# Two-layer conditioned network mixing gated recurrence, sparse attention and state-space blocks

A Trainium2 kernel in Tile, and a series of changes to it. Each change is traced through the code, then its result is given.

The kernel runs two layers over 512 tokens of width 1024, held feature-major in the eight `X` tiles, with feed-forward blocks and a `mixer` whose gates and shifts come from a conditioning vector. Projections split both operands into F32R high and low parts and accumulate three products in PSUM. In `mixer`, `zipped` interleaves the Python generators `dsa`, `hgrn`, `queries`, `conv` and `gates` by always advancing the one with the smallest key, and `ssd` follows in a call of its own; this fixes only the order in which instructions are written. Tile derives the semaphores from the recorded reads and writes, and hands out the slots of each tag in first-write order. The "H" tiles `hh` and `hl` carry the normalised input that `fm` and `tm_group` read.

## The inputs

The reference program's inputs, by name, type and shape:

~~~text
x: float32 [1, 512, 1024]
c: float32 [1, 1024]
w_ada: float32 [2, 1024, 9216]
b_ada: float32 [2, 9216]
norm_g: float32 [2, 3, 1024]
w_ffn_gu: float32 [2, 2, 1024, 5632]
w_ffn_down: float32 [2, 2, 2816, 1024]
w_in: float32 [2, 1024, 3536]
w_out: float32 [2, 1024, 1024]
lb_logits: float32 [2, 256]
hg_norm_g: float32 [2, 256]
idx_k_norm_g: float32 [2, 64]
idx_k_norm_b: float32 [2, 64]
conv_w: float32 [2, 4, 1024]
conv_b: float32 [2, 1024]
dt_bias: float32 [2, 8]
a_log: float32 [2, 8]
d_skip: float32 [2, 8]
ssm_norm_g: float32 [2, 512]
final_norm_g: float32 [1024]
~~~

## The kernel

This version passes the check below. Parts that the changes do not touch are left out, as marked.

~~~python
import math
from contextlib import ExitStack
import numpy as np
import concourse.bacc as bacc
import concourse.bass as bass
import concourse.tile as tile
from concourse import mybir
from concourse.bass_utils import run_bass_kernel_spmd
F32 = mybir.dt.float32
F32R = mybir.dt.float32r
U8 = mybir.dt.uint8
AF = mybir.ActivationFunctionType
OP = mybir.AluOpType
AX = mybir.AxisListType
P = 128
D = 1024
S = 512
NF = D // P
NB = S // P
DEPTH = 2
DFF = 2816
NJ = DFF // P
EPS = 1e-6
NEG = -1e30
GONE = -3e38
TOPK = 128
IH = 8
AH = 4
SH = 8
WAHEAD = 3000
SEQ = "xwxwxwxxxxx"
WE = (1, 0, 0, 1)
KR = (3, 4)
NA = 8
ZD, ZH, ZQ, ZC, ZG = (0.18, 0.44), (0.0, 0.94), (0.02, 0.44), (0.05, 0.76), (0.82, 0.87)
SLOTS = {"H": 16, "A": 12, "B": 16, "C": 16}
WBUF = 3
NU = 18
DSPLIT = ((0, 6), (6, 11))
LEVELS = (64, 32, 16, 8, 4, 2, 1)
C_UP, C_LOW, C_NEG, C_COSF, C_SINF, C_COST, C_SINT, C_END = 0, 128, 256, 384, 896, 1408, 1536, 1664
V_BADA, V_NG, V_HGG, V_SSG, V_CW, V_CB, V_DS, V_END = 0, 72, 96, 98, 102, 134, 142, 146
R_KG, R_KB, R_DTB, R_ALOG, R_END = 0, 64, 128, 136, 144
def body(nc, tc, A):
    ctx = ExitStack()
    with ctx:
        pool = lambda name, bufs, **kw: ctx.enter_context(tc.tile_pool(name=name, bufs=bufs, **kw))
        cp = pool("consts", 1)
        wp = pool("weights", 4)
        ap = pool("acts", 1)
        sp = pool("small", 2)
        pm = pool("psmm", 3, space=bass.MemoryType.PSUM)
        pq = pool("pssm", 2, space=bass.MemoryType.PSUM)
        V, ACT, PE, GP = nc.vector, nc.scalar, nc.tensor, nc.gpsimd
        def act(tag, name, dt=F32, shape=(P, S)):
            return ap.tile(list(shape), dt, name=name, tag="act" + tag, bufs=SLOTS[tag])
        def mm(name, shape=(P, S)):
            return pm.tile(list(shape), F32, name=name, tag="mm")
        def sm(name, shape=(P, S)):
            return pq.tile(list(shape), F32, name=name, tag="sm", bufs=3)
        def hm(name, shape=(P, S)):
            return pq.tile(list(shape), F32, name=name, tag="hm", bufs=2)
        def blk(b):
            return slice(b * P, (b + 1) * P)
        with tc.high_priority(0):
            ident = cp.tile([P, P], F32, name="ident")
            nc.sync.dma_start(ident, A["ident"])
            cT = cp.tile([P, NF], F32, name="cT")
            nc.sync.dma_start(cT, A["cT"])
            vec = [cp.tile([P, V_END], F32, name=f"vec{l}") for l in range(DEPTH)]
            nc.sync.dma_start(vec[0], A["vecs"][0])
            X = []
            for f in range(NF):
                t = cp.tile([P, S], F32, name=f"x{f}")
                nc.sync.dma_start(t, A["xT"][:, f, :])
                X.append(t)
        cst = cp.tile([P, C_END], F32, name="cst")
        upm = cst[:, C_UP:C_UP + P]
        lowm = cst[:, C_LOW:C_LOW + P]
        negm = cst[:, C_NEG:C_NEG + P]
        cosF = cst[:, C_COSF:C_COSF + S]
        sinF = cst[:, C_SINF:C_SINF + S]
        cosT = cst[:, C_COST:C_COST + P].rearrange("p (b i) -> p b i", b=NB)
        sinT = cst[:, C_SINT:C_SINT + P].rearrange("p (b i) -> p b i", b=NB)
        fng = cp.tile([P, NF], F32, name="fng")
        masks = cp.tile([P, len(LEVELS), NB * 64], U8, name="masks")
        lbl = cp.tile([P, DEPTH, 2], F32, name="lbl")
        rows = [cp.tile([P, R_END], F32, name=f"rows{l}") for l in range(DEPTH)]
        def late_constants():
            nc.sync.dma_start(cst, A["cst"])
            nc.sync.dma_start(vec[1], A["vecs"][1])
            nc.sync.dma_start(fng, A["fng"])
            nc.sync.dma_start(lbl, A["lbl"])
            for l in range(DEPTH):
                nc.sync.dma_start(rows[l], A["rows"][l])
        ones = cp.tile([P, P], F32, name="ones")
        V.memset(ones, 1.0)
        mhalf = cp.tile([P, 16], F32, name="mhalf")
        V.memset(mhalf, -0.5)
        cond = cp.tile([P, NF], F32, name="cond")
        with tc.high_priority(0):
            ACT.activation(cond, cT, AF.Silu)
            crow = cp.tile([P, 2, S], F32, name="crow")
            for h in range(2):
# ... lines 105 to 108 left out
        lbs = cp.tile([P, DEPTH, 2, 2], F32, name="lbs")
        def lower_bounds():
            w = cp.tile([P, 4, 2], F32, name="lbw")
            e0, e1, t0 = w[:, 0], w[:, 1], w[:, 2]
            V.tensor_tensor(t0, lbl[:, 0], lbl[:, 1], op=OP.max)
            V.tensor_tensor(e0, lbl[:, 0], t0, op=OP.subtract)
            V.tensor_tensor(e1, lbl[:, 1], t0, op=OP.subtract)
# ... lines 116 to 125 left out
        mod = [cp.tile([P, NU, 4], F32, name=f"mod{l}") for l in range(DEPTH)]
        gsc = [cp.tile([P, 3, NF], F32, name=f"gsc{l}") for l in range(DEPTH)]
        gate_of = lambda l, i, f: mod[l][:, i * 6 + 4 + f // 4, f % 4:f % 4 + 1]
        shift_of = lambda l, i, f: mod[l][:, i * 6 + f // 2, 2 * (f % 2) + 1:2 * (f % 2) + 2]
        def ada(l, u, first=False):
            part = sp.tile([P, 4, 2], F32, name="adap", bufs=3)
            for q in range(8):
# ... lines 133 to 139 left out
                if first and q % 4 == 3:
                    ada_fin(l, u, part, (c - 1, c + 1))
                    yield
            if not first:
                ada_fin(l, u, part, (0, 4))
        def ada_fin(l, u, part, cs):
# ... lines 146 to 157 left out
        def ada_side(items):
            for it in items:
                if it:
                    for _ in ada(*it):
                        pass
                yield
        HS = S // 2
        half = lambda th: slice(th * HS, (th + 1) * HS)
        ssq_t = {}
        def sumsq(f, eng=GP):
            if f == 0:
                ssq_t["t"] = act("A" if eng is V else "C", "ssq")
                ACT.activation(ssq_t["t"], X[f], AF.Square)
                return
            sq = act("A" if eng is V else "C", "sq")
            ACT.activation(sq, X[f], AF.Square)
            (eng if f < NF - 1 else V).tensor_add(ssq_t["t"], ssq_t["t"], sq)
        def update(f, ps, gate, nxt, done):
            V.scalar_tensor_tensor(X[f], ps, gate, X[f], op0=OP.mult, op1=OP.add)
            if done:
                sumsq(f)
            if nxt:
                xsplit(*nxt, f)
        def rstd(bs, tag):
            n = len(bs)
            ps = tag("msps", (P, n))
            for i, b in enumerate(bs):
                PE.matmul(ps[:, i:i + 1], ssq_t["t"][:, blk(b)], ones[:, 0:1], start=True, stop=True)
            rs = sp.tile([P, n], F32, name="rs")
            V.tensor_scalar(rs, ps, 1.0 / D, EPS, op0=OP.mult, op1=OP.add)
            GP.tensor_tensor(rs, rs, mhalf[:, :n], op=OP.pow)
            return rs
        def spread_rows(rs, tag):
            n = rs.shape[-1]
            rb = tag("rsb", (P, n * P))
            for i in range(n):
                PE.transpose(rb[:, blk(i)], rs[:, i:i + 1].to_broadcast([P, P]), ident)
            return rb
        def first_tiles():
            hh = [act("H", "hhi", F32R) for f in range(NF)]
            hl = [act("H", "hlo", F32R) for f in range(NF)]
            return hh, hl
        ahead = []
        def xsplit(l, i, f):
            hi, lo = act("H", "xhi", F32R), act("H", "xlo", F32R)
            g = gsc[l][:, i, f:f + 1]
            ACT.activation(hi, X[f], AF.Copy, scale=g)
            V.scalar_tensor_tensor(lo, X[f], g, hi.bitcast(F32), op0=OP.mult, op1=OP.subtract)
            ahead.append((hi, lo))
        def lead(l, i, ws, ps):
            ts = []
            with tc.high_priority(WAHEAD):
                for wh, wl, raw in ws:
                    t = act("A", "shw", shape=(P, P))
                    V.tensor_scalar(t, raw[:, blk(0)], shift_of(l, i, 0), None, op0=OP.mult)
                    for q in range(1, NF):
# ... lines 214 to 228 left out
            sb = sp.tile([P, 2], F32, name="sb")
# ... lines 230 to 245 left out
        def weights(src, n, keep=False):
            with tc.high_priority(max(0, min(WAHEAD, tc.cur_priority - floor[0]))):
                raw = wp.tile([P, n], F32, name="wraw", tag="wraw")
                nc.sync.dma_start(raw, src)
                hi = wp.tile([P, n], F32R, name="whi", tag="whi", bufs=WBUF)
                lo = wp.tile([P, n], F32R, name="wlo", tag="wlo", bufs=WBUF)
                ACT.activation(hi, raw, AF.Copy)
                V.tensor_sub(lo, raw, hi.bitcast(F32))
            return (hi, lo, raw) if keep else (hi, lo)
        def mm3(ps, wh, wl, xh, xl, first, last):
            PE.matmul(ps, wh, xh, start=first, stop=False)
            PE.matmul(ps, wh, xl, start=False, stop=False)
            PE.matmul(ps, wl, xh, start=False, stop=last)
        floor = [0, None]
        def begin(pre):
            with tc.high_priority(0):
# ... lines 262 to 267 left out
                W = {}
                def product(k, j):
                    b = blk(k % 4)
                    for (wh, wl), ps in zip(W[j], pre[j]):
                        mm3(ps, wh[k // 4][:, b], wl[k // 4][:, b], hh[k], hl[k], k == 0, k == NF - 1)
# ... lines 273 to 294 left out
        def first_weights(src, eng, big):
            raw = wp.tile([P, 1024], F32, name="wraw", tag="wraw")
            nc.sync.dma_start(raw, src)
            hi, lo = [], []
            if big:
                h = wp.tile([P, 1024], F32R, name="whi", tag="whi", bufs=WBUF)
                t = wp.tile([P, 1024], F32R, name="wlo", tag="wlo", bufs=WBUF)
# ... lines 302 to 309 left out
        def ffn(l, w, side, nxt):
# ... lines 311 to 318 left out
            for hf in range(2):
                ah, al = [], []
                for jj in range(n):
# ... lines 322 to 346 left out
                    if l == 0 and i == 0 and j == 0:
                        with tc.issue_after(floor[1]):
                            late_constants()
                    next(side, None)
                for f in range(NF):
                    pd = mm("pd")
                    ws = [weights(A["wdn"][l, w, hf, f, :, j0 * P:j1 * P], (j1 - j0) * P) for j0, j1 in DSPLIT]
                    for (wh, wl), (j0, j1) in zip(ws, DSPLIT):
                        for j in range(j0, j1):
                            mm3(pd, wh[:, blk(j - j0)], wl[:, blk(j - j0)], ah[j], al[j], j == 0, j == n - 1)
                    update(f, pd, gate_of(l, i, f), nxt if hf else None, hf)
                    next(side, None)
        def bc(t, n, m):
            return t[:, :, None].to_broadcast([P, n, m])
        def mixer(l, nxt):
            iqp = [mm("pf") for _ in range(2)]
            hh, hl, sb, rb = lead(l, 1, [weights(A["winF"][l, 2 + c], 1024, True) for c in range(2)], iqp)
            vc, rw = vec[l], rows[l]
            def fm(c):
                wh, wl = weights(A["winF"][l, c], 1024)
                ps = mm("pf")
                for k in range(NF):
                    mm3(ps, wh[:, blk(k)], wl[:, blk(k)], hh[k], hl[k], k == 0, k == NF - 1)
                return ps
            def tm_group(name, n, kc):
                pp = [mm("pt", (P, 2, n)) for _ in range(2)]
                ps = [pp[b // 2][:, b % 2] for b in range(NB)]
                ws = [weights(A[name][l, q], kc * n) for q in range(NF // kc)]
                for kk in range(NF):
                    wh, wl = ws[kk // kc]
                    k = kk % kc
                    wk = slice(k * n, (k + 1) * n)
                    for b in range(NB):
                        o = ps[b]
                        first = kk == 0 and b % 2 == 0
                        last = kk == NF - 1 and b % 2 == 1
                        g = dict(skip_group_check=True)
                        PE.matmul(o, hh[kk][:, blk(b)], wh[:, wk], start=first, stop=False, **g)
                        PE.matmul(o, hl[kk][:, blk(b)], wh[:, wk], start=False, stop=False, **g)
                        PE.matmul(o, hh[kk][:, blk(b)], wl[:, wk], start=False, stop=last, **g)
                return ps
            def rope_fm(ps, c=None):
                raw = act("A", "rraw")
                if c is None:
                    ACT.activation(raw, ps, AF.Copy)
                else:
# ... lines 393 to 402 left out
            iqr = [rope_fm(iqp[c], c) for c in range(2)]
            kx = act("A", "kx", shape=(P, 2, NB, 64))
            av = sp.tile([P, NB, 64], F32, name="av", bufs=1)
            iw = sp.tile([P, NB, IH], F32, name="iw", bufs=1)
            dtr = sp.tile([P, NB, SH], F32, name="dtr", bufs=1)
# ... lines 408 to 415 left out
            mean = sp.tile([P, NB], F32, name="lnm")
# ... lines 417 to 419 left out
            lsq = sp.tile([P, NB, 64], F32, name="lsq", bufs=1)
            ACT.activation(lsq, ik, AF.Square)
            var = sp.tile([P, NB], F32, name="lnv")
# ... lines 423 to 428 left out
            t1 = sp.tile([P, NB, 32], F32, name="rt1")
            kT = []
            for w in (1, 0):
                kr = act("A", "kr", shape=(P, NB, 2, 64))
                x1, x2 = kx[:, w, :, 0:32], kx[:, w, :, 32:64]
                o1, o2 = kr[:, :, 0, 0:32], kr[:, :, 0, 32:64]
# ... lines 435 to 450 left out
            def topk():
                for j in range(1, NB):
                    n = (j + 1) * P
                    acc = act("A", "iacc")
                    for h in range(IH):
                        pl = sm("ipl")
                        ph = slice((h % 2) * 64, (h % 2) * 64 + 64)
                        PE.matmul(pl[:, :n], iqr[h // 2][ph, blk(j)], ikT[ph, :n], start=True, stop=True)
                        rl = act("A", "irl")
                        ACT.activation(rl[:, :n], pl[:, :n], AF.Relu)
                        w = iw[:, j, h:h + 1]
                        if h == 0:
                            V.tensor_scalar(acc[:, :n], rl[:, :n], w, None, op0=OP.mult)
                        else:
                            V.scalar_tensor_tensor(acc[:, :n], rl[:, :n], w, acc[:, :n], op0=OP.mult, op1=OP.add)
                    V.tensor_tensor(acc[:, blk(j)], acc[:, blk(j)], negm, op=OP.add)
                    selb[j] = acc
                yield
                for j in range(1, NB):
                    n = (j + 1) * P
                    acc = selb[j]
                    m8 = sp.tile([P, 8], F32, name="m8")
                    for r in range(TOPK // 8):
                        V.max(m8, acc[:, :n])
                        V.match_replace(acc[:, :n], m8, acc[:, :n], GONE)
                        if r % 4 == 3:
                            yield
                    V.tensor_scalar(acc[:, :n], acc[:, :n], -2e38, NEG, op0=OP.is_gt, op1=OP.mult)
                    V.tensor_tensor(acc[:, blk(j)], acc[:, blk(j)], negm, op=OP.min)
            Yhg = [None, None]
            xbc, sg, sz = [], [], []
            aqr = []
            def queries():
                for c in range(2):
                    aqr.append(rope_fm(fm(c)))
                    yield
            def conv():
                for f in range(NF):
                    ps = fm(10 + f)
                    raw, t = act("C", "xraw"), act("C", "xbc")
                    cw = lambda i: vc[:, V_CW + i * 8 + f:V_CW + i * 8 + f + 1]
                    ACT.activation(raw, ps, AF.Copy)
                    ACT.activation(t, raw, AF.Identity, scale=cw(3), bias=vc[:, V_CB + f:V_CB + f + 1])
                    for s_ in range(1, 4):
                        V.scalar_tensor_tensor(t[:, s_:], raw[:, :S - s_], cw(3 - s_), t[:, s_:],
                                               op0=OP.mult, op1=OP.add)
                    ACT.activation(t, t, AF.Silu)
                    xbc.append(t)
                    yield
            def gates():
                pG = tm_group("winG", 256, 4)
                sg[:] = [act("C", "sg", shape=(P, 2, 256)) for _ in range(2)]
                for b in range(NB):
                    ACT.activation(sg[b // 2][:, b % 2], pG[b], AF.Silu)
                yield
                sz[:] = [act("C", "sz") for _ in range(NB)]
                for half in range(2):
                    pC = tm_group(f"winC{half}", 256, 4)
                    for b in range(NB):
                        ACT.activation(sz[b][:, half * 256:half * 256 + 256], pC[b], AF.Silu)
                    yield
            vv = []
            def hgrn():
                pH = tm_group("winV", 256, 4)
                vv[:] = [act("B", "vv", shape=(P, 2, 256)) for _ in range(2)]
                for b in range(NB):
                    ACT.activation(vv[b // 2][:, b % 2], pH[b], AF.Copy)
                yield
                kf, lf = [], []
                for f in range(2):
# ... lines 521 to 525 left out
                    V.tensor_scalar(l_, l_, ub, lbs[:, l, 0, f:f + 1], op0=OP.mult, op1=OP.add)
                    V.tensor_scalar(l_, l_, 1e-30, None, op0=OP.max)
                    ACT.activation(k_, k_, AF.Copy, scale=ub)
                    kf.append(k_)
                    lf.append(l_)
                for f in range(2):
                    ACT.activation(lf[f], lf[f], AF.Ln)
                yield
                q = []
                for f in range(2):
# ... lines 536 to 540 left out
                for f in range(2):
# ... lines 542 to 544 left out
                    bf.append(u)
                Asc = [[act("B", "asc", shape=(P, NB, P)) for _ in range(2)] for _ in range(2)]
                for par in range(2):
                    for f in range(2):
# ... lines 549 to 552 left out
                        V.tensor_tensor(Asc[par][f], ps, ident[:, None, :].to_broadcast([P, NB, P]), op=OP.mult)
                yield
                for li, m in enumerate(LEVELS):
                    g = S // (2 * m)
# ... lines 557 to 568 left out
                    for par in range(2):
                        ph = slice(par * 64, par * 64 + 64)
                        for f in range(2):
# ... lines 572 to 575 left out
                            V.copy_predicated(v4(Asc[par][f].rearrange("p b t -> p (b t)"))[:, :, 1],
                                              masks[:, li].rearrange("p (g m) -> p g m", m=m), v4(ps)[:, :, 1])
                    yield
                kd = [act("B", "kd", shape=(P, NB, P)) for _ in range(2)]
                for f in range(2):
                    e = act("B", "lev")
# ... lines 582 to 590 left out
                    GP.tensor_tensor(q[f], q[f], bf[f], op=OP.mult)
                yield
                St = [None, None]
                hss = sp.tile([P, NB, 4], F32, name="hss")
                for i in range(2):
                    Yhg[i] = act("B", "yhg", shape=(P, 2, 256))
                for b in range(NB):
                    po = hm("hpo", (P, 2, P))
# ... lines 599 to 607 left out
                    if b < NB - 1:
                        for f in range(2):
                            pk = hm("hps", (P, P))
                            PE.matmul(pk, kd[f][:, b], vb[:, blk(f)], start=True, stop=True)
                            sn = sp.tile([P, P], F32, name="hst", bufs=4)
# ... lines 613 to 624 left out
                    sq = sp.tile([P, 4, 64], F32, name="hsq")
                    ACT.activation(sq, o.rearrange("p (h v) -> p h v", h=4), AF.Square)
                    V.tensor_reduce(hss[:, b], sq, axis=AX.X, op=OP.add)
                yield
                hs2 = hss.rearrange("p b h -> p (b h)")
                V.tensor_scalar(hs2, hs2, 1.0 / 64, EPS, op0=OP.mult, op1=OP.add)
                GP.tensor_tensor(hs2, hs2, mhalf, op=OP.pow)
                for b in range(NB):
                    o3 = Yhg[b // 2][:, b % 2].rearrange("p (h v) -> p h v", h=4)
                    V.tensor_tensor(o3, o3, bc(hss[:, b], 4, 64), op=OP.mult)
            def zipped(*gens):
                todo = [[t0, (t1 - t0) / n, g] for g, n, t0, t1 in gens]
                while todo:
                    e = min(todo, key=lambda e: e[0])
                    e[0] += e[1]
                    if next(e[2], e) is e:
                        todo.remove(e)
            Yatt = [act("A", "yatt", shape=(P, 2, 256)) for _ in range(2)]
            def attend(j):
                n = (j + 1) * P
                po = sm("apo", (P, AH, 64))
                rsum = sp.tile([P, AH], F32, name="rsum")
                for h in range(AH):
                    ph = slice((h % 2) * 64, (h % 2) * 64 + 64)
                    pl = sm("apl")
                    PE.matmul(pl[:, :n], aqr[h // 2][ph, blk(j)], akT[ph, :n], start=True, stop=True)
                    pe = act("A", "pexp")
                    mx = sp.tile([P, 1], F32, name="amx", bufs=4)
                    bias = negm if j == 0 else selb[j][:, :n]
                    V.tensor_tensor_reduce(pe[:, :n], pl[:, :n], bias, 1.0, GONE, op0=OP.add, op1=OP.max,
                                           accum_out=mx)
                    V.tensor_scalar(mx, mx, -0.125, None, op0=OP.mult)
                    ACT.activation(pe[:, :n], pe[:, :n], AF.Exp, scale=0.125, bias=mx,
                                   accum_out=rsum[:, h:h + 1])
                    pt = sm("apt")
                    for s_ in range(j + 1):
                        PE.transpose(pt[:, blk(s_)], pe[:, blk(s_)], ident)
                    pT = act("A", "pT")
                    ACT.activation(pT[:, :n], pt[:, :n], AF.Copy)
                    for s_ in range(j + 1):
                        PE.matmul(po[:, h], pT[:, blk(s_)], av[:, s_], start=s_ == 0, stop=s_ == j)
                V.reciprocal(rsum, rsum)
                V.tensor_tensor(Yatt[j // 2][:, j % 2].rearrange("p (h v) -> p h v", h=AH), po,
                                bc(rsum, AH, 64), op=OP.mult)
            def attends():
                for j in range(NB):
                    attend(j)
                    yield
            def dsa():
                yield from topk()
                yield from attends()
            zipped((dsa(), 17, *ZD), (hgrn(), 12, *ZH), (queries(), 2, *ZQ), (conv(), 8, *ZC), (gates(), 3, *ZG))
            Yss = []
            def ssd():
                NH = NB * SH
                fl = lambda t: t.rearrange("p b h -> p (b h)")
                dt = sp.tile([P, NB, SH], F32, name="dt", bufs=1)
                V.tensor_tensor(dtr, dtr, rw[:, None, R_DTB:R_DTB + SH].to_broadcast([P, NB, SH]), op=OP.add)
                u1 = sp.tile([P, NB, SH], F32, name="spu", bufs=1)
                u2 = sp.tile([P, NB, SH], F32, name="spv", bufs=1)
                u3 = sp.tile([P, NB, SH], F32, name="spw", bufs=1)
                V.tensor_scalar(u1, dtr, 0.0, None, op0=OP.max)
                V.scalar_tensor_tensor(fl(u2), fl(u1), -2.0, fl(dtr), op0=OP.mult, op1=OP.add)
                ACT.activation(u2, u2, AF.Exp)
# ... lines 689 to 698 left out
                am = sp.tile([P, SH], F32, name="am")
                ACT.activation(am, rw[:, R_ALOG:R_ALOG + SH], AF.Exp)
                da = sp.tile([P, NB, SH], F32, name="da", bufs=1)
                V.tensor_tensor(da, dt, am[:, None, :].to_broadcast([P, NB, SH]), op=OP.mult)
                V.tensor_scalar(da, da, -1.0, None, op0=OP.mult)
                pa = mm("pacs", (P, 3, NH))
                for i, m_ in enumerate((upm, lowm, ones)):
                    PE.matmul(pa[:, i], m_, fl(da), start=True, stop=True)
                acs = sp.tile([P, NB, SH], F32, name="acs", bufs=1)
                dec = sp.tile([P, 3, NB, SH], F32, name="dec", bufs=1)
                V.tensor_copy(fl(acs), pa[:, 0])
                ACT.activation(dec.rearrange("p i b h -> p i (b h)"), pa, AF.Exp)
                dsd = act("H", "dsd", shape=(P, 4, P))
                for f in range(4):
                    GP.tensor_scalar(dsd[:, f], ident, vc[:, V_DS + f:V_DS + f + 1], None, op0=OP.mult)
                prev = None
                sss = sp.tile([P, NB, 2], F32, name="sss")
                for b in range(NB):
                    yield
                    px = mm("pxs")
                    for f in range(4):
                        PE.transpose(px[:, blk(f)], xbc[f][:, blk(b)], ident)
                    xdt = act("H", "xdt", shape=(P, SH, 64))
                    V.tensor_tensor(xdt, px.rearrange("p (h v) -> p h v", h=SH), bc(dt[:, b], SH, 64), op=OP.mult)
                    pcb = mm("pcb", (P, 2, P))
                    for g in range(2):
                        PE.matmul(pcb[:, g], xbc[4 + g][:, blk(b)], xbc[6 + g][:, blk(b)], start=True, stop=True)
                    cbm = sp.tile([P, 2, P], F32, name="cbm")
                    V.tensor_tensor(cbm, pcb, upm[:, None, :].to_broadcast([P, 2, P]), op=OP.mult)
                    mts = []
                    for g in range(2):
                        pr = mm("prow", (P, 4, P))
                        mt = act("H", "mt", shape=(P, 4, P))
                        for r in range(4):
                            h = g * 4 + r
                            PE.transpose(pr[:, r], acs[:, b, h:h + 1].to_broadcast([P, P]), ident)
                        for r in range(4):
                            h = g * 4 + r
                            ACT.activation(mt[:, r], pr[:, r], AF.Relu, scale=-1.0, bias=acs[:, b, h:h + 1])
                        ACT.activation(mt, mt, AF.Exp, scale=-1.0)
                        V.tensor_tensor(mt, mt, cbm[:, g, None, :].to_broadcast([P, 4, P]), op=OP.mult)
                        mts.append(mt)
                    py = mm("pyd")
                    for f in range(4):
                        PE.matmul(py[:, blk(f)], xbc[f][:, blk(b)], dsd[:, f], start=True, stop=False,
                                  skip_group_check=True)
                        for h in (2 * f, 2 * f + 1):
                            PE.matmul(py[:, h * 64:(h + 1) * 64], mts[h // 4][:, h % 4], xdt[:, h], start=False,
                                      stop=True, skip_group_check=True)
                    if b:
                        yb = act("H", "yss")
                        pf = mm("pyo")
                        for g in range(2):
                            PE.matmul(pf[:, g * 256:(g + 1) * 256], xbc[6 + g][:, blk(b)],
                                      prev[:, g * 4:g * 4 + 4], start=True, stop=True)
                        y3 = yb.rearrange("p (h v) -> p h v", h=SH)
                        V.tensor_tensor(y3, pf.rearrange("p (h v) -> p h v", h=SH), bc(dec[:, 0, b], SH, 64), op=OP.mult)
                        V.tensor_add(yb, yb, py)
                        V.tensor_mul(sz[b], sz[b], yb)
                        yb = sz[b]
                    else:
                        yb = sz[b]
                        V.tensor_mul(yb, py, sz[b])
                    Yss.append(yb)
                    for g in range(2):
                        sq = sp.tile([P, 256], F32, name="ssq", bufs=1)
                        ACT.activation(sq, yb[:, g * 256:(g + 1) * 256], AF.Square, accum_out=sss[:, b, g:g + 1])
                    if b < NB - 1:
                        GP.tensor_tensor(xdt, xdt, bc(dec[:, 1, b], SH, 64), op=OP.mult)
                        pbt = mm("pbt", (P, 2, P))
                        for g in range(2):
                            PE.transpose(pbt[:, g], xbc[4 + g][:, blk(b)], ident)
                        bt = sp.tile([P, 2, P], F32, name="bt")
                        ACT.activation(bt, pbt, AF.Copy)
                        pst = mm("pst", (P, SH, 64))
                        for g in range(2):
                            PE.matmul(pst[:, g * 4:g * 4 + 4], bt[:, g], xdt[:, g * 4:g * 4 + 4], start=True, stop=True)
                        nx = act("H", "prev", shape=(P, SH, 64))
                        if b == 0:
                            ACT.activation(nx, pst, AF.Copy)
                        else:
                            GP.tensor_tensor(nx, prev, bc(dec[:, 2, b], SH, 64), op=OP.mult)
                            V.tensor_add(nx, nx, pst)
                        prev = nx
                ss2 = sss.rearrange("p b g -> p (b g)")
                V.tensor_scalar(ss2, ss2, 1.0 / 256, EPS, op0=OP.mult, op1=OP.add)
                GP.tensor_tensor(ss2, ss2, mhalf[:, :2 * NB], op=OP.pow)
                for b in range(NB):
                    for g in range(2):
                        yg = Yss[b][:, g * 256:(g + 1) * 256]
                        V.tensor_scalar(yg, yg, sss[:, b, g:g + 1], None, op0=OP.mult)
            for i in range(2):
                V.tensor_tensor(Yhg[i], Yhg[i], sg[i], op=OP.mult)
            zipped((ssd(), 1, 0, 1))
            def ycols(f, b):
                if f >= 4:
                    return Yss[b][:, blk(f - 4)]
                return (Yhg if f < 2 else Yatt)[b // 2][:, b % 2, blk(f % 2)]
            yh, yl = {}, {}
            def ysplit(f, tag):
                ps = hm("pyt")
                for b in range(NB):
                    PE.transpose(ps[:, blk(b)], ycols(f, b), ident)
# ... lines 802 to 811 left out
            def project(last):
                order = (4, 5, 6, 7) if last else (0, 1, 2, 3)
                for f in range(NF):
                    if f % 2 == 0:
                        wh, wl = weights(A["wout"][l, last, f // 2], 1024)
                    ps = mm("po") if last else hm("po")
                    for i, k in enumerate(order):
                        w = blk(f % 2 * 4 + i)
                        mm3(ps, wh[:, w], wl[:, w], yh[k], yl[k], i == 0, i == 3)
                    update(f, ps, gate_of(l, 1, f), nxt if last else None, last)
# ... lines 822 to 827 left out
        U = lambda l, *r: [(l, u) for u in r]
# ... lines 829 to 834 left out
        for l in range(DEPTH):
            ffn(l, 0, ada_side(sides.get((l, 0), [])), (l, 1))
            if l == 0:
                with tc.high_priority(WAHEAD):
                    for h in range(2):
                        mraw = wp.tile([P, 4, NB * 64], F32, name="mraw", tag="wraw")
                        n = min(4, len(LEVELS) - 4 * h)
                        nc.sync.dma_start(mraw[:, :n], A["masks"][:, 4 * h:4 * h + n])
                        V.tensor_copy(masks[:, 4 * h:4 * h + n], mraw[:, :n])
# ... lines 844 to 846 left out
        for th in range(2):
            rb = spread_rows(rstd((2 * th, 2 * th + 1), sm), sm)
            for f in range(NF):
                t = act("C", "fin", shape=(P, HS))
                V.scalar_tensor_tensor(t, X[f][:, half(th)], fng[:, f:f + 1], rb, op0=OP.mult, op1=OP.mult)
                nc.sync.dma_start(A["out"][:, f, half(th)], t)
def constants():
    i = np.arange(P)
    inv = (1.0 / (np.float32(10000.0) ** (np.arange(0, 64, 2, dtype=np.float32) / np.float32(64)))).astype(np.float32)
    ang = np.arange(S, dtype=np.float32)[:, None] * inv[None, :]
    cos, sin = np.cos(ang).astype(np.float32), np.sin(ang).astype(np.float32)
    cst = np.zeros((P, C_END), np.float32)
    cst[:, C_UP:C_UP + P] = i[:, None] <= i[None, :]
    cst[:, C_LOW:C_LOW + P] = i[:, None] > i[None, :]
    cst[:, C_NEG:C_NEG + P] = np.where(i[None, :] > i[:, None], NEG, 0.0)
    cst[:, C_COSF:C_COSF + S] = cos.T[i % 32]
    cst[:, C_SINF:C_SINF + S] = sin.T[i % 32] * np.where(i % 64 < 32, -1.0, 1.0)[:, None]
    cst[:, C_COST:C_COST + P] = cos.reshape(NB, P, 32).transpose(1, 0, 2).reshape(P, P)
    cst[:, C_SINT:C_SINT + P] = sin.reshape(NB, P, 32).transpose(1, 0, 2).reshape(P, P)
    masks = np.zeros((P, len(LEVELS), NB * 64), np.float32)
    for li, m in enumerate(LEVELS):
        t = i.reshape(-1, 2, m)[:, 1].reshape(-1)[None, :]
        s = i[:, None]
        masks[:, li] = np.tile((s // (2 * m) == t // (2 * m)) & (s % (2 * m) < m), (1, NB))
    return cst, masks
def lay_out(x, c, w_ada, b_ada, norm_g, w_ffn_gu, w_ffn_down, w_in, w_out, lb_logits, hg_norm_g,
            idx_k_norm_g, idx_k_norm_b, conv_w, conv_b, dt_bias, a_log, d_skip, ssm_norm_g, final_norm_g):
    C = np.ascontiguousarray
    fm = lambda v: v.reshape(-1, P).T
    I = {}
# ... lines 877 to 887 left out
    for l in range(DEPTH):
        vecs.append(np.concatenate(
            [ba[l], fm(norm_g[l].reshape(-1)), fm(hg_norm_g[l]), fm(ssm_norm_g[l]),
             fm(conv_w[l].reshape(-1)), fm(conv_b[l]), fm(np.repeat(d_skip[l], 64))], axis=1))
        rows.append(np.broadcast_to(np.concatenate([idx_k_norm_g[l], idx_k_norm_b[l], dt_bias[l], a_log[l]]),
                                    (P, R_END)))
    I["vecs"] = C(np.stack(vecs))
    I["rows"] = C(np.stack(rows))
    I["lbl"] = C(lb_logits.reshape(DEPTH, 2, P).transpose(2, 0, 1))
    I["fng"] = C(fm(final_norm_g))
    I["wgu"] = C(w_ffn_gu.reshape(DEPTH, 2, NF, P, 2, NJ, P).transpose(0, 1, 5, 4, 3, 2, 6)
                 .reshape(DEPTH, 2, NJ, 2, P, 1024))
    I["wdn"] = C(w_ffn_down.reshape(DEPTH, 2, 2, NJ // 2, P, NF, P).transpose(0, 1, 2, 5, 4, 3, 6)
                 .reshape(DEPTH, 2, 2, NF, P, NJ // 2 * P))
    hq, hf, hi, hg, aq, ak, av, iq, ik, iw, sz, sxbc, sdt = np.split(
        w_in, [256, 512, 768, 1024, 1280, 1344, 1408, 1920, 1984, 1992, 2504, 3528], axis=2)
    F = np.concatenate([aq, iq, hf, hq, sxbc], axis=2)
    I["winF"] = C(F.reshape(DEPTH, NF, P, 18, P).transpose(0, 3, 2, 1, 4).reshape(DEPTH, 18, P, 1024))
    def tm(parts, kc):
        w = np.concatenate(parts, axis=2)
        n = w.shape[2]
        return C(w.reshape(DEPTH, NF // kc, kc, P, n).transpose(0, 1, 3, 2, 4).reshape(DEPTH, NF // kc, P, kc * n))
    I["winV"] = tm([hi], 4)
    I["winB"] = tm([ak, av, ik, iw, sdt], 4)
    I["winG"] = tm([hg], 4)
    I["winC0"] = tm([sz[:, :, :256]], 4)
    I["winC1"] = tm([sz[:, :, 256:]], 4)
    I["wout"] = C(w_out.reshape(DEPTH, 2, 4, P, 4, 2, P).transpose(0, 1, 4, 3, 5, 2, 6).reshape(DEPTH, 2, 4, P, 1024))
    I["cst"], I["masks"] = constants()
    I["ident"] = np.eye(P, dtype=np.float32)
    return I
def build(I):
    nc = bacc.Bacc("TRN2", target_bir_lowering=False, num_devices=1)
    A = {k: nc.dram_tensor(k, v.shape, mybir.dt.from_np(v.dtype), kind="ExternalInput").ap() for k, v in I.items()}
    A["out"] = nc.dram_tensor("out", (P, NF, S), F32, kind="ExternalOutput").ap()
    with tile.TileContext(nc, schedule_with_timeline_sim=True) as tc:
        body(nc, tc, A)
    if not nc.is_finalized():
        nc.finalize()
    return nc
def kernel(**inputs):
    I = lay_out(**{k: np.asarray(v) for k, v in inputs.items()})
    nc = build(I)
    r = run_bass_kernel_spmd(nc, [I], core_ids=[0])
    out = r.results[0]["out"]
    return np.ascontiguousarray(out.transpose(1, 0, 2).reshape(D, S).T)[None]
~~~

## The check

Each version is built for the chip and then run in the instruction-level simulator with its race detector on. The run must end, and the outputs must be finite and agree with the reference within bounds. A version can fail by a data race (a PSUM bank conflict among them), a semaphore race, a deadlock, NaN or inf, wrong values, a read of memory that it has not written, or a refusal by the build. The simulator fills memory that was never written with NaN and refuses most reads of bytes that still belong to an earlier tile. Tile gives a tile its slot at its first write; tiles of one tag take their slots in the order in which the code first writes them, while other ready work may be reordered; a deadlock over slots is found when the kernel is built.

## Change 1, to the kernel above

~~~diff
--- before.py
+++ after.py
@@ -32,8 +32,10 @@
 WE = (1, 0, 0, 1)
 KR = (3, 4)
 NA = 8
-ZD, ZH, ZQ, ZC, ZG = (0.18, 0.44), (0.0, 0.94), (0.02, 0.44), (0.05, 0.76), (0.82, 0.87)
-SLOTS = {"H": 16, "A": 12, "B": 16, "C": 16}
+ZD, ZH, ZQ, ZC, ZG = (0.18, 0.44), (0.0, 0.94), (0.15, 0.38), (0.05, 0.76), (0.73, 0.87)
+ZS = (0.75, 1.0)
+WRAW = 3
+SLOTS = {"H": 16, "A": 11, "B": 16, "C": 13, "D": 6}
 WBUF = 3
 NU = 18
 DSPLIT = ((0, 6), (6, 11))
@@ -46,7 +48,7 @@
     with ctx:
         pool = lambda name, bufs, **kw: ctx.enter_context(tc.tile_pool(name=name, bufs=bufs, **kw))
         cp = pool("consts", 1)
-        wp = pool("weights", 4)
+        wp = pool("weights", WRAW)
         ap = pool("acts", 1)
         sp = pool("small", 2)
         pm = pool("psmm", 3, space=bass.MemoryType.PSUM)
@@ -503,11 +505,13 @@
                 for b in range(NB):
                     ACT.activation(sg[b // 2][:, b % 2], pG[b], AF.Silu)
                 yield
-                sz[:] = [act("C", "sz") for _ in range(NB)]
+                zs = [act("C", "sz") for _ in range(NB)]
                 for half in range(2):
                     pC = tm_group(f"winC{half}", 256, 4)
                     for b in range(NB):
-                        ACT.activation(sz[b][:, half * 256:half * 256 + 256], pC[b], AF.Silu)
+                        ACT.activation(zs[b][:, half * 256:half * 256 + 256], pC[b], AF.Silu)
+                    if half:
+                        sz.extend(zs)
                     yield
             vv = []
             def hgrn():
@@ -637,8 +641,11 @@
                 while todo:
                     e = min(todo, key=lambda e: e[0])
                     e[0] += e[1]
-                    if next(e[2], e) is e:
+                    r = next(e[2], e)
+                    if r is e:
                         todo.remove(e)
+                    elif r == "wait":
+                        e[0] = max(e[0], min(t[0] for t in todo if t is not e) + 1e-6)
             Yatt = [act("A", "yatt", shape=(P, 2, 256)) for _ in range(2)]
             def attend(j):
                 n = (j + 1) * P
@@ -673,7 +680,6 @@
             def dsa():
                 yield from topk()
                 yield from attends()
-            zipped((dsa(), 17, *ZD), (hgrn(), 12, *ZH), (queries(), 2, *ZQ), (conv(), 8, *ZC), (gates(), 3, *ZG))
             Yss = []
             def ssd():
                 NH = NB * SH
@@ -708,11 +714,13 @@
                 dec = sp.tile([P, 3, NB, SH], F32, name="dec", bufs=1)
                 V.tensor_copy(fl(acs), pa[:, 0])
                 ACT.activation(dec.rearrange("p i b h -> p i (b h)"), pa, AF.Exp)
-                dsd = act("H", "dsd", shape=(P, 4, P))
+                dsd = act("D", "dsd", shape=(P, 4, P))
                 for f in range(4):
                     GP.tensor_scalar(dsd[:, f], ident, vc[:, V_DS + f:V_DS + f + 1], None, op0=OP.mult)
                 prev = None
                 sss = sp.tile([P, NB, 2], F32, name="sss")
+                while len(xbc) < NF:
+                    yield "wait"
                 for b in range(NB):
                     yield
                     px = mm("pxs")
@@ -745,8 +753,10 @@
                         for h in (2 * f, 2 * f + 1):
                             PE.matmul(py[:, h * 64:(h + 1) * 64], mts[h // 4][:, h % 4], xdt[:, h], start=False,
                                       stop=True, skip_group_check=True)
+                    while len(sz) < NB:
+                        yield "wait"
                     if b:
-                        yb = act("H", "yss")
+                        yb = act("D", "yss")
                         pf = mm("pyo")
                         for g in range(2):
                             PE.matmul(pf[:, g * 256:(g + 1) * 256], xbc[6 + g][:, blk(b)],
@@ -773,7 +783,7 @@
                         pst = mm("pst", (P, SH, 64))
                         for g in range(2):
                             PE.matmul(pst[:, g * 4:g * 4 + 4], bt[:, g], xdt[:, g * 4:g * 4 + 4], start=True, stop=True)
-                        nx = act("H", "prev", shape=(P, SH, 64))
+                        nx = act("D", "prev", shape=(P, SH, 64))
                         if b == 0:
                             ACT.activation(nx, pst, AF.Copy)
                         else:
@@ -787,9 +797,10 @@
                     for g in range(2):
                         yg = Yss[b][:, g * 256:(g + 1) * 256]
                         V.tensor_scalar(yg, yg, sss[:, b, g:g + 1], None, op0=OP.mult)
+            zipped((dsa(), 17, *ZD), (hgrn(), 12, *ZH), (queries(), 2, *ZQ), (conv(), 8, *ZC), (gates(), 3, *ZG),
+                   (ssd(), 5, *ZS))
             for i in range(2):
                 V.tensor_tensor(Yhg[i], Yhg[i], sg[i], op=OP.mult)
-            zipped((ssd(), 1, 0, 1))
             def ycols(f, b):
                 if f >= 4:
                     return Yss[b][:, blk(f - 4)]
~~~

The change runs `ssd` inside the main `zipped` call with "wait" yields, publishes `sz` after both halves, resizes `SLOTS` and the weights pool, and moves `dsd`, `yss` and `prev` to tag "D". Two things are to be checked: whether `xdt` and `mt` can get "H" slots while `hh` and `hl` are still read, and whether `sz` is complete when `ssd` reads it.

`hh` and `hl` are eight tiles each and take all 16 "H" slots. `gates` reads them in `tm_group(f"winC{half}", 256, 4)` at keys 0.777 and 0.823. `ssd` starts at 0.75 with a step of 0.05, so it writes block 0 up to `pyd` at 0.80, between the two halves. The `xdt` and both `mt` of block 0 therefore need slots that come free only after the `winC1` matmuls.

Those matmuls fill two `pt` tiles of tag "mm", which has three slots. In code order block 0 first writes `pxs`, `pcb`, two `prow` and `pyd`, and the `pt` pair comes after them. `pcb` leaves through `cbm`. `pxs` is freed only by the write of `xdt`, and each `prow` only by the Relu into its `mt`. These three hold every slot, so `pyd` waits, `pt` waits behind it, `hh` and `hl` keep "H", and `xdt` and `mt` never start. The circle is closed.

`sz` itself is safe: `sz.extend(zs)` follows both halves, and `while len(sz) < NB` stands before its first use.

Verdict: it deadlocks.

Result: the version deadlocked.

~~~text
DeadlockException: Deadlock detected!
Tile xdt_5289 (needed by I-5290, InstTensorTensor from kernel.py::730) is waiting for a slot of tag 'actH' of pool 'acts' (bufs=16); all of that tag's slots are held by hhi_3210, hhi_3214, hhi_3220, hhi_3226, hhi_3232, hhi_3238, hhi_3244, hhi_3250, hlo_3218, hlo_3224, hlo_3230, hlo_3236, hlo_3242, hlo_3248, hlo_3254, hlo_3256.
Tile hst_13921 (needed by I-13922, InstMemset from kernel.py::617) is waiting for a slot of tag 'hst' (without tag= or offset=, a tile's tag is its name) of pool 'small' (bufs=4); all of that tag's slots are held by hst_13875, hst_13881, hst_13898, hst_13904.
Tile pyd_5320 (needed by I-5321, InstMatmult from kernel.py::751) is waiting for a slot of tag 'mm' of pool 'psmm' (bufs=3); all of that tag's slots are held by prow_5296, prow_5308, pxs_5284.
[cut]
~~~

## Change 2, to the kernel above

~~~diff
--- before.py
+++ after.py
@@ -32,8 +32,10 @@
 WE = (1, 0, 0, 1)
 KR = (3, 4)
 NA = 8
-ZD, ZH, ZQ, ZC, ZG = (0.18, 0.44), (0.0, 0.94), (0.02, 0.44), (0.05, 0.76), (0.82, 0.87)
-SLOTS = {"H": 16, "A": 12, "B": 16, "C": 16}
+ZD, ZH, ZQ, ZC, ZG = (0.18, 0.44), (0.0, 0.94), (0.15, 0.38), (0.05, 0.76), (0.73, 0.87)
+ZS = (0.75, 1.0)
+WRAW = 3
+SLOTS = {"H": 16, "A": 11, "B": 16, "C": 13, "D": 6}
 WBUF = 3
 NU = 18
 DSPLIT = ((0, 6), (6, 11))
@@ -46,7 +48,7 @@
     with ctx:
         pool = lambda name, bufs, **kw: ctx.enter_context(tc.tile_pool(name=name, bufs=bufs, **kw))
         cp = pool("consts", 1)
-        wp = pool("weights", 4)
+        wp = pool("weights", WRAW)
         ap = pool("acts", 1)
         sp = pool("small", 2)
         pm = pool("psmm", 3, space=bass.MemoryType.PSUM)
@@ -637,8 +639,11 @@
                 while todo:
                     e = min(todo, key=lambda e: e[0])
                     e[0] += e[1]
-                    if next(e[2], e) is e:
+                    r = next(e[2], e)
+                    if r is e:
                         todo.remove(e)
+                    elif r == "wait":
+                        e[0] = max(e[0], min(t[0] for t in todo if t is not e) + 1e-6)
             Yatt = [act("A", "yatt", shape=(P, 2, 256)) for _ in range(2)]
             def attend(j):
                 n = (j + 1) * P
@@ -673,7 +678,6 @@
             def dsa():
                 yield from topk()
                 yield from attends()
-            zipped((dsa(), 17, *ZD), (hgrn(), 12, *ZH), (queries(), 2, *ZQ), (conv(), 8, *ZC), (gates(), 3, *ZG))
             Yss = []
             def ssd():
                 NH = NB * SH
@@ -708,17 +712,19 @@
                 dec = sp.tile([P, 3, NB, SH], F32, name="dec", bufs=1)
                 V.tensor_copy(fl(acs), pa[:, 0])
                 ACT.activation(dec.rearrange("p i b h -> p i (b h)"), pa, AF.Exp)
-                dsd = act("H", "dsd", shape=(P, 4, P))
+                dsd = act("D", "dsd", shape=(P, 4, P))
                 for f in range(4):
                     GP.tensor_scalar(dsd[:, f], ident, vc[:, V_DS + f:V_DS + f + 1], None, op0=OP.mult)
                 prev = None
                 sss = sp.tile([P, NB, 2], F32, name="sss")
+                while len(xbc) < NF:
+                    yield "wait"
                 for b in range(NB):
                     yield
                     px = mm("pxs")
                     for f in range(4):
                         PE.transpose(px[:, blk(f)], xbc[f][:, blk(b)], ident)
-                    xdt = act("H", "xdt", shape=(P, SH, 64))
+                    xdt = act("D", "xdt", shape=(P, SH, 64))
                     V.tensor_tensor(xdt, px.rearrange("p (h v) -> p h v", h=SH), bc(dt[:, b], SH, 64), op=OP.mult)
                     pcb = mm("pcb", (P, 2, P))
                     for g in range(2):
@@ -728,7 +734,7 @@
                     mts = []
                     for g in range(2):
                         pr = mm("prow", (P, 4, P))
-                        mt = act("H", "mt", shape=(P, 4, P))
+                        mt = act("D", "mt", shape=(P, 4, P))
                         for r in range(4):
                             h = g * 4 + r
                             PE.transpose(pr[:, r], acs[:, b, h:h + 1].to_broadcast([P, P]), ident)
@@ -745,8 +751,10 @@
                         for h in (2 * f, 2 * f + 1):
                             PE.matmul(py[:, h * 64:(h + 1) * 64], mts[h // 4][:, h % 4], xdt[:, h], start=False,
                                       stop=True, skip_group_check=True)
+                    while len(sz) < NB:
+                        yield "wait"
                     if b:
-                        yb = act("H", "yss")
+                        yb = act("D", "yss")
                         pf = mm("pyo")
                         for g in range(2):
                             PE.matmul(pf[:, g * 256:(g + 1) * 256], xbc[6 + g][:, blk(b)],
@@ -773,7 +781,7 @@
                         pst = mm("pst", (P, SH, 64))
                         for g in range(2):
                             PE.matmul(pst[:, g * 4:g * 4 + 4], bt[:, g], xdt[:, g * 4:g * 4 + 4], start=True, stop=True)
-                        nx = act("H", "prev", shape=(P, SH, 64))
+                        nx = act("D", "prev", shape=(P, SH, 64))
                         if b == 0:
                             ACT.activation(nx, pst, AF.Copy)
                         else:
@@ -787,9 +795,10 @@
                     for g in range(2):
                         yg = Yss[b][:, g * 256:(g + 1) * 256]
                         V.tensor_scalar(yg, yg, sss[:, b, g:g + 1], None, op0=OP.mult)
+            zipped((dsa(), 17, *ZD), (hgrn(), 12, *ZH), (queries(), 2, *ZQ), (conv(), 8, *ZC), (gates(), 3, *ZG),
+                   (ssd(), 5, *ZS))
             for i in range(2):
                 V.tensor_tensor(Yhg[i], Yhg[i], sg[i], op=OP.mult)
-            zipped((ssd(), 1, 0, 1))
             def ycols(f, b):
                 if f >= 4:
                     return Yss[b][:, blk(f - 4)]
~~~

The change runs `ssd` inside the main `zipped` call with "wait" yields, moves its `act` tiles to a six-slot tag "D", and resizes the other pools. Two things are to be checked: whether both halves of `sz[b]` are written by `gates` before `ssd` reads them, and whether six "D" slots cover `dsd`, `xdt`, `mt`, `yss` and `prev` in their first-write order.

`gates` executes `sz[:] = [act("C", "sz") for _ in range(NB)]` at its second step, key 0.777. The list then has four entries, and only columns 0 to 255 of each are written. The second half is written at the third step, key 0.823. `ssd` starts at 0.75 with a step of 0.05, so its block 0 is written at 0.80. There `while len(sz) < NB` compares 4 with 4 and does not yield.

`V.tensor_mul(yb, py, sz[b])` then reads all 512 columns of `sz[0]`. Columns 256 to 511 have no earlier writer, so Tile has nothing to order the read after. Those bytes of the "C" slot belong to the slot's earlier use, by tiles such as `xraw` of `conv`, and the simulator refuses the read. A chip would be harmed as well: it would multiply stale data, and the late Silu would then overwrite half of `Yss[0]`.

The six "D" slots hold: `dsd`, `xdt`, two `mt` and `prev` make five in block 0, and the `py` matmuls release the `mt` pair for block 1.

Verdict: it reads memory that it has not written, or goes out of bounds.

Result: the version read memory that it had not written, or went out of bounds.

~~~text
RuntimeError: Attempt to read data for sbuf tensor sz_5140 (id: 823) accessed memory that's potentially conflicting with
  - xraw_4780 (line 58, 
~~~

## Change 3, to the kernel above

~~~diff
--- before.py
+++ after.py
@@ -32,8 +32,10 @@
 WE = (1, 0, 0, 1)
 KR = (3, 4)
 NA = 8
-ZD, ZH, ZQ, ZC, ZG = (0.18, 0.44), (0.0, 0.94), (0.02, 0.44), (0.05, 0.76), (0.82, 0.87)
-SLOTS = {"H": 16, "A": 12, "B": 16, "C": 16}
+ZD, ZH, ZQ, ZC, ZG = (0.18, 0.44), (0.0, 0.94), (0.15, 0.38), (0.05, 0.76), (0.73, 0.87)
+ZS = (0.75, 1.0)
+WRAW = 3
+SLOTS = {"H": 16, "A": 11, "B": 16, "C": 13, "D": 6}
 WBUF = 3
 NU = 18
 DSPLIT = ((0, 6), (6, 11))
@@ -46,7 +48,7 @@
     with ctx:
         pool = lambda name, bufs, **kw: ctx.enter_context(tc.tile_pool(name=name, bufs=bufs, **kw))
         cp = pool("consts", 1)
-        wp = pool("weights", 4)
+        wp = pool("weights", WRAW)
         ap = pool("acts", 1)
         sp = pool("small", 2)
         pm = pool("psmm", 3, space=bass.MemoryType.PSUM)
@@ -503,11 +505,13 @@
                 for b in range(NB):
                     ACT.activation(sg[b // 2][:, b % 2], pG[b], AF.Silu)
                 yield
-                sz[:] = [act("C", "sz") for _ in range(NB)]
+                zs = [act("C", "sz") for _ in range(NB)]
                 for half in range(2):
                     pC = tm_group(f"winC{half}", 256, 4)
                     for b in range(NB):
-                        ACT.activation(sz[b][:, half * 256:half * 256 + 256], pC[b], AF.Silu)
+                        ACT.activation(zs[b][:, half * 256:half * 256 + 256], pC[b], AF.Silu)
+                    if half:
+                        sz.extend(zs)
                     yield
             vv = []
             def hgrn():
@@ -637,8 +641,11 @@
                 while todo:
                     e = min(todo, key=lambda e: e[0])
                     e[0] += e[1]
-                    if next(e[2], e) is e:
+                    r = next(e[2], e)
+                    if r is e:
                         todo.remove(e)
+                    elif r == "wait":
+                        e[0] = max(e[0], min(t[0] for t in todo if t is not e) + 1e-6)
             Yatt = [act("A", "yatt", shape=(P, 2, 256)) for _ in range(2)]
             def attend(j):
                 n = (j + 1) * P
@@ -673,7 +680,6 @@
             def dsa():
                 yield from topk()
                 yield from attends()
-            zipped((dsa(), 17, *ZD), (hgrn(), 12, *ZH), (queries(), 2, *ZQ), (conv(), 8, *ZC), (gates(), 3, *ZG))
             Yss = []
             def ssd():
                 NH = NB * SH
@@ -708,17 +714,19 @@
                 dec = sp.tile([P, 3, NB, SH], F32, name="dec", bufs=1)
                 V.tensor_copy(fl(acs), pa[:, 0])
                 ACT.activation(dec.rearrange("p i b h -> p i (b h)"), pa, AF.Exp)
-                dsd = act("H", "dsd", shape=(P, 4, P))
+                dsd = act("D", "dsd", shape=(P, 4, P))
                 for f in range(4):
                     GP.tensor_scalar(dsd[:, f], ident, vc[:, V_DS + f:V_DS + f + 1], None, op0=OP.mult)
                 prev = None
                 sss = sp.tile([P, NB, 2], F32, name="sss")
+                while len(xbc) < NF:
+                    yield "wait"
                 for b in range(NB):
                     yield
                     px = mm("pxs")
                     for f in range(4):
                         PE.transpose(px[:, blk(f)], xbc[f][:, blk(b)], ident)
-                    xdt = act("H", "xdt", shape=(P, SH, 64))
+                    xdt = act("D", "xdt", shape=(P, SH, 64))
                     V.tensor_tensor(xdt, px.rearrange("p (h v) -> p h v", h=SH), bc(dt[:, b], SH, 64), op=OP.mult)
                     pcb = mm("pcb", (P, 2, P))
                     for g in range(2):
@@ -728,7 +736,7 @@
                     mts = []
                     for g in range(2):
                         pr = mm("prow", (P, 4, P))
-                        mt = act("H", "mt", shape=(P, 4, P))
+                        mt = act("D", "mt", shape=(P, 4, P))
                         for r in range(4):
                             h = g * 4 + r
                             PE.transpose(pr[:, r], acs[:, b, h:h + 1].to_broadcast([P, P]), ident)
@@ -745,8 +753,10 @@
                         for h in (2 * f, 2 * f + 1):
                             PE.matmul(py[:, h * 64:(h + 1) * 64], mts[h // 4][:, h % 4], xdt[:, h], start=False,
                                       stop=True, skip_group_check=True)
+                    while len(sz) < NB:
+                        yield "wait"
                     if b:
-                        yb = act("H", "yss")
+                        yb = act("D", "yss")
                         pf = mm("pyo")
                         for g in range(2):
                             PE.matmul(pf[:, g * 256:(g + 1) * 256], xbc[6 + g][:, blk(b)],
@@ -773,7 +783,7 @@
                         pst = mm("pst", (P, SH, 64))
                         for g in range(2):
                             PE.matmul(pst[:, g * 4:g * 4 + 4], bt[:, g], xdt[:, g * 4:g * 4 + 4], start=True, stop=True)
-                        nx = act("H", "prev", shape=(P, SH, 64))
+                        nx = act("D", "prev", shape=(P, SH, 64))
                         if b == 0:
                             ACT.activation(nx, pst, AF.Copy)
                         else:
@@ -787,9 +797,10 @@
                     for g in range(2):
                         yg = Yss[b][:, g * 256:(g + 1) * 256]
                         V.tensor_scalar(yg, yg, sss[:, b, g:g + 1], None, op0=OP.mult)
+            zipped((dsa(), 17, *ZD), (hgrn(), 12, *ZH), (queries(), 2, *ZQ), (conv(), 8, *ZC), (gates(), 3, *ZG),
+                   (ssd(), 5, *ZS))
             for i in range(2):
                 V.tensor_tensor(Yhg[i], Yhg[i], sg[i], op=OP.mult)
-            zipped((ssd(), 1, 0, 1))
             def ycols(f, b):
                 if f >= 4:
                     return Yss[b][:, blk(f - 4)]
~~~

The change runs `ssd` inside the main `zipped` call with "wait" yields, publishes `sz` after its second half, moves all `ssd` `act` tiles to tag "D", and resizes pools. Two things are to be checked: whether 13 "C" slots serve `xbc`, `sg` and `sz` without a circular wait, and whether six "D" slots serve `ssd`'s tiles in their first-write order.

`conv` appends its eighth `xbc` at key 0.671. `gates` first writes two `sg` at 0.73 and four `zs` at 0.777, which makes 14 tiles for 13 "C" slots. The fourth `zs` takes the slot of `sg[0]`, freed by `V.tensor_tensor(Yhg[i], Yhg[i], sg[i], op=OP.mult)`. That line needs `hgrn`, whose `kd`, `lev` and `yhg` are in "B" and whose loop after `St` uses `hpo` and `hps` of "hm"; its output is computed without `sz`. The wait ends without `ssd`. `ssd` finds `sz` empty at 0.80 and resumes at 0.85, after the second half at 0.823.

"D" is first written in the order `dsd`, `xdt`, two `mt`, `prev`: five in block 0. In block 1 `xdt` is the sixth, and the new `mt` pair follows the release of the old one by the `py` matmuls. `dsd`, the old `prev`, `xdt`, two `mt` and `yss` then make six. The new `prev` takes an `mt` slot, since the `py` matmuls do not need it. Two extra 2 KiB slots equal the 4 KiB `wraw` buffer given up.

Verdict: it passes the check.

Result: the version passed the check.

## Change 4, on top of change 3

~~~diff
--- before.py
+++ after.py
@@ -641,11 +641,8 @@
                 while todo:
                     e = min(todo, key=lambda e: e[0])
                     e[0] += e[1]
-                    r = next(e[2], e)
-                    if r is e:
+                    if next(e[2], e) is e:
                         todo.remove(e)
-                    elif r == "wait":
-                        e[0] = max(e[0], min(t[0] for t in todo if t is not e) + 1e-6)
             Yatt = [act("A", "yatt", shape=(P, 2, 256)) for _ in range(2)]
             def attend(j):
                 n = (j + 1) * P
@@ -680,6 +677,7 @@
             def dsa():
                 yield from topk()
                 yield from attends()
+            zipped((dsa(), 17, *ZD), (hgrn(), 12, *ZH), (queries(), 2, *ZQ), (conv(), 8, *ZC), (gates(), 3, *ZG))
             Yss = []
             def ssd():
                 NH = NB * SH
@@ -714,13 +712,11 @@
                 dec = sp.tile([P, 3, NB, SH], F32, name="dec", bufs=1)
                 V.tensor_copy(fl(acs), pa[:, 0])
                 ACT.activation(dec.rearrange("p i b h -> p i (b h)"), pa, AF.Exp)
-                dsd = act("D", "dsd", shape=(P, 4, P))
+                dsd = act("H", "dsd", shape=(P, 4, P))
                 for f in range(4):
                     GP.tensor_scalar(dsd[:, f], ident, vc[:, V_DS + f:V_DS + f + 1], None, op0=OP.mult)
                 prev = None
                 sss = sp.tile([P, NB, 2], F32, name="sss")
-                while len(xbc) < NF:
-                    yield "wait"
                 for b in range(NB):
                     yield
                     px = mm("pxs")
@@ -783,7 +779,7 @@
                         pst = mm("pst", (P, SH, 64))
                         for g in range(2):
                             PE.matmul(pst[:, g * 4:g * 4 + 4], bt[:, g], xdt[:, g * 4:g * 4 + 4], start=True, stop=True)
-                        nx = act("D", "prev", shape=(P, SH, 64))
+                        nx = act("H", "prev", shape=(P, SH, 64))
                         if b == 0:
                             ACT.activation(nx, pst, AF.Copy)
                         else:
@@ -797,10 +793,9 @@
                     for g in range(2):
                         yg = Yss[b][:, g * 256:(g + 1) * 256]
                         V.tensor_scalar(yg, yg, sss[:, b, g:g + 1], None, op0=OP.mult)
-            zipped((dsa(), 17, *ZD), (hgrn(), 12, *ZH), (queries(), 2, *ZQ), (conv(), 8, *ZC), (gates(), 3, *ZG),
-                   (ssd(), 5, *ZS))
             for i in range(2):
                 V.tensor_tensor(Yhg[i], Yhg[i], sg[i], op=OP.mult)
+            zipped((ssd(), 1, 0, 1))
             def ycols(f, b):
                 if f >= 4:
                     return Yss[b][:, blk(f - 4)]
~~~

The change takes `ssd` back out of the main `zipped` call into its own later call, drops the "wait" handling and the `xbc` wait, and returns `dsd` and `prev` to tag "H". Two things are to be checked: whether 13 "C" slots serve `xbc`, `sg` and `sz` without a circular wait, and whether `sz` is full when `ssd` reaches its remaining wait loop.

The main call again writes eight `xbc`, two `sg` and four `zs`, 14 tiles for 13 "C" slots. The fourth `zs` waits for `sg[0]`, whose reader `V.tensor_tensor(Yhg[i], Yhg[i], sg[i], op=OP.mult)` needs only `hgrn` besides. The last two loops of `hgrn` draw on "B", "hm" and the small pool, not on "C". Meanwhile the second `pt` of `winC0` keeps one "mm" slot and the `winC1` pair takes the other two, so every read of `hh` and `hl` can finish.

`zipped` returns only when each of its five generators has ended, so `sz.extend(zs)` has run and `sz` has four entries before `ssd` starts. `while len(sz) < NB` is false at every block, and the dropped "wait" branch has nothing to handle. `xbc` likewise has eight entries before its first index.

`dsd` and `prev` come after all reads of `hh` and `hl` in code order, so the 16 "H" slots fall free without them. "D" now carries `xdt`, two `mt` and `yss`, at most four tiles a block for six slots.

Verdict: it passes the check.

Result: the version passed the check.

## Change 5, on top of change 3

~~~diff
--- before.py
+++ after.py
@@ -680,6 +680,7 @@
             def dsa():
                 yield from topk()
                 yield from attends()
+            zipped((dsa(), 17, *ZD), (hgrn(), 12, *ZH), (queries(), 2, *ZQ), (conv(), 8, *ZC), (gates(), 3, *ZG))
             Yss = []
             def ssd():
                 NH = NB * SH
@@ -714,7 +715,7 @@
                 dec = sp.tile([P, 3, NB, SH], F32, name="dec", bufs=1)
                 V.tensor_copy(fl(acs), pa[:, 0])
                 ACT.activation(dec.rearrange("p i b h -> p i (b h)"), pa, AF.Exp)
-                dsd = act("D", "dsd", shape=(P, 4, P))
+                dsd = act("H", "dsd", shape=(P, 4, P))
                 for f in range(4):
                     GP.tensor_scalar(dsd[:, f], ident, vc[:, V_DS + f:V_DS + f + 1], None, op0=OP.mult)
                 prev = None
~~~

The change adds a `zipped` call over `dsa`, `hgrn`, `queries`, `conv` and `gates` before `ssd` is defined, keeps the later six-generator call, and moves `dsd` to tag "H". Two things are to be checked: whether 13 "C" slots hold every `xbc`, `sg` and `sz` tile live across both calls, and whether `dsd` can get an "H" slot while `hh` and `hl` are still read.

The added call runs `conv` and `gates` to their end, and the later call creates and runs all five generators again. The first pass leaves eight `xbc` and four `sz`, 12 of the 13 "C" slots; its `sg` pair is replaced by `sg[:] =` and has no reader. `ssd` indexes `xbc[0]` to `xbc[7]` and `sz[b]`, the entries of the first pass, so those 12 stay held. The second `conv` writes `xraw` into the 13th slot, and its `xbc` waits for `ssd` to release one.

`ssd` reads `xbc` through block 3, and each `py` begins with a matmul on `dsd`. `dsd` needs one of the 16 "H" slots, all held by `hh` and `hl`, which `fm(10 + f)` of the second `conv` still reads. The next `xraw` stands behind the waiting `xbc` in "C", so its `pf` is not emptied. Three "mm" slots cannot take the seven `pf` that remain, so those reads never finish. `dsd` waits for `conv`, `conv` for a "C" slot, and that slot for `ssd`, which waits for `dsd`.

Verdict: it deadlocks.

Result: the version deadlocked.

~~~text
DeadlockException: Deadlock detected!
Tile dsd_7026 (needed by I-7027, InstTensorScalarPtr from kernel.py::720) is waiting for a slot of tag 'actH' of pool 'acts' (bufs=16); all of that tag's slots are held by hhi_3210, hhi_3214, hhi_3220, hhi_3226, hhi_3232, hhi_3238, hhi_3244, hhi_3250, hlo_3218, hlo_3224, hlo_3230, hlo_3236, hlo_3242, hlo_3248, hlo_3254, hlo_3256.
Tile rope_4238 (needed by I-4239, InstDMACopy from kernel.py::400) is waiting for a slot of tag 'actA' of pool 'acts' (bufs=11); all of that tag's slots are held by iacc_3960, iacc_4002, iacc_4044, kT_3442, kT_3457, rope_3262, rope_3273, rope_3492, rope_3533, rope_3848, rraw_4236.
[cut]
~~~
